# A change to a kernel

A Trainium2 kernel in Tile. Each change is traced through the code before it is run; then its result is given, and at the end why.

## The inputs

From the reference program:

~~~python
D_MODEL = 1024
BATCH = 1
SEQ = 512
DEPTH = 2
CTX_LEN = 256
GRID_W = 64
EPS = 1e-6
BRANCH_W = 512
N_BRANCH = 3
CONV_K = 4
DK_A = 128
H_A = BRANCH_W // DK_A
W_A = H_A * DK_A
CHUNK = 64
W_B = BRANCH_W
NB_B = 8
BW_B = W_B // NB_B
RGLRU_C = 8.0
DH_C = 128
H_C = BRANCH_W // DH_C
W_C = H_C * DH_C
WIN_R = 8
WIN_C = 16
QCB = 16
KCB = 32
ROPE_BASE = 10000.0
SPLIT_SIZES = (3 * W_A, W_A, 2 * H_A, 2 * H_A, W_B, W_B, 3 * W_C, W_C, N_BRANCH * D_MODEL)
N_IN = sum(SPLIT_SIZES)
kernel_name = "hybrid_gdn_rglru_natten_prefix_trunk"
_drawn_inputs = setup_inputs
def setup_inputs(seed: int = 0) -> dict:
    key = jax.random.key(seed)
    ks = jax.random.split(key, 24)
    f32 = jnp.float32
    def nrm(k, shape, s):
        return jax.random.normal(k, shape, f32) * s
    dt = jnp.exp(jax.random.uniform(ks[11], (DEPTH, 2, H_A), f32, math.log(1e-3), math.log(1e-1)))
    lam_a = jax.random.uniform(ks[19], (DEPTH, 2, W_B), f32, 0.9, 0.999) ** (1.0 / RGLRU_C)
    return {
        "x": nrm(ks[0], (BATCH, SEQ, D_MODEL), 1.0),
        "c": nrm(ks[1], (BATCH, D_MODEL), 1.0),
        "ctx": nrm(ks[2], (BATCH, CTX_LEN, D_MODEL), 1.0),
        "c_ctx": nrm(ks[3], (D_MODEL,), 1.0),
        "w_mod": nrm(ks[4], (DEPTH, D_MODEL, 3 * D_MODEL), 0.5 * D_MODEL ** -0.5),
        "b_mod": nrm(ks[5], (DEPTH, 3 * D_MODEL), 0.02),
        "g_pre": 1.0 + nrm(ks[6], (DEPTH, D_MODEL), 0.02),
        "g_post": 1.0 + nrm(ks[7], (DEPTH, D_MODEL), 0.02),
        "w_in": nrm(ks[8], (DEPTH, D_MODEL, N_IN), D_MODEL ** -0.5),
        "conv_a": nrm(ks[9], (DEPTH, CONV_K, 3 * W_A), CONV_K ** -0.5),
        "a_log": jnp.log(jax.random.uniform(ks[10], (DEPTH, 2, H_A), f32, 1.0, 16.0)),
        "dt_bias": dt + jnp.log(-jnp.expm1(-dt)),
        "onorm_a": 1.0 + nrm(ks[12], (DEPTH, DK_A), 0.02),
        "conv_b": nrm(ks[13], (DEPTH, CONV_K, W_B), CONV_K ** -0.5),
        "conv_b_bias": nrm(ks[14], (DEPTH, W_B), 0.02),
        "lru_wa": nrm(ks[15], (DEPTH, 2, NB_B, BW_B, BW_B), BW_B ** -0.5),
        "lru_ba": nrm(ks[16], (DEPTH, 2, W_B), 0.02),
        "lru_wx": nrm(ks[17], (DEPTH, 2, NB_B, BW_B, BW_B), BW_B ** -0.5),
        "lru_bx": nrm(ks[18], (DEPTH, 2, W_B), 0.02),
        "lru_lam": jnp.log(lam_a) - jnp.log1p(-lam_a),
        "rpb": nrm(ks[20], (DEPTH, H_C, 2 * WIN_R - 1, 2 * WIN_C - 1), 0.02),
        "w_branch": nrm(ks[21], (DEPTH, N_BRANCH, BRANCH_W, D_MODEL), BRANCH_W ** -0.5),
        "w_out": nrm(ks[22], (DEPTH, D_MODEL, D_MODEL), D_MODEL ** -0.5),
    }
def setup_inputs(seed=0):
    import zlib
    import numpy as np
    out = dict(_drawn_inputs(seed))
    spreads = {}
    factors = {'g_pre': 5.693,
     'g_post': 6.897,
     'a_log': 2.768,
     'onorm_a': 8.0,
     'lru_ba': 8.0,
     'lru_bx': 8.0,
     'rpb': 34.112}
    for name, (base, spread) in spreads.items():
        noise = np.random.default_rng([zlib.crc32(name.encode()), seed]).standard_normal(out[name].shape)
        drawn = base * np.exp(spread * noise) if base else spread * noise
        out[name] = __import__('jax').numpy.asarray(drawn.astype(out[name].dtype))
    for name, factor in factors.items():
        out[name] = (out[name] * factor).astype(out[name].dtype)
    return out
~~~

## The kernel

This version passes the check below. Parts that the changes do not touch are left out, as marked.

~~~python
import math
from contextlib import ExitStack
import numpy as np
import concourse.bass as bass
import concourse.tile as tile
from concourse import mybir
F32 = mybir.dt.float32
F16 = mybir.dt.float16
F32R = mybir.dt.float32r
I32 = mybir.dt.int32
AF = mybir.ActivationFunctionType
OP = mybir.AluOpType
PSUM = bass.MemoryType.PSUM
P = 128
D = 1024
KD = D // P
SEQ = 512
CTX = 256
NT = SEQ + CTX
LT = SEQ // P
TT = NT // P
DEPTH = 2
EPS = 1e-6
NH = 4
GAP = 2
FETCH = 2.0
ORDERED = {mybir.EngineType.PE, mybir.EngineType.DVE, mybir.EngineType.Activation, mybir.EngineType.Pool}
LAT = 0.2
SLACK = -0.2
FINE = ("k", "q", "v", "g")
SH = 16.0
SW = 128.0
UN = 1.0 / (SH * SW)
ORDER_F = (4, 5, 0, 1, 2, 3)
ORDER_R = (5, 4, 3, 2, 1, 0)
NEG = -1.0e30
RGLRU_C = 8.0
ATT = 1.0 / math.sqrt(128.0)
class Task:
    def __init__(self, gen, rank, at):
        self.gen, self.rank, self.at, self.gate, self.done = gen, rank, at, None, False
class Flow:
    def __init__(self):
        self.now, self.tasks = 0.0, []
        self.free, self.ready, self.used, self.near = {}, {}, {}, {}
        self.banks, self.kept, self.wire, self.ring = [None] * 5, set(), 0.0, []
        self.spent, self.touch, self.sp, self.pool = set(), {}, 0.0, []
    def spawn(self, gen, rank, delay=0.0):
        t = Task(gen, rank, self.now + delay)
        self.tasks.append(t)
        return t
# ... lines 52 to 96 left out
        end = self.free[eng] = start + us
        self.last = (start, us)
        if eng == "pool" and us > 0.25:
            self.pool = self.pool[-20:] + [(start, end)]
        for x in ins:
            self.used[x.name] = max(self.used.get(x.name, 0.0), end)
            if x.space == PSUM:
                self.touch[x.name] = (eng, end)
        for x in (aps[0], kw.get("accum_out")):
            if x is not None:
                self.ready[x.name] = end + LAT
                self.near[x.name] = eng
    def sooner(self, n, src):
        r = self.ready.get(src.name, 0.0)
        return (max(self.free.get("dve", 0.0), r) + n / 960.0 + 0.07
                < max(self.free.get("act", 0.0), r) + n / 1200.0 + 0.09)
    def fetched(self, dst, ring=False):
        at = max(self.now, self.sp)
        if ring:
            i = self.ring.index(dst.name)
            if i > 2:
                at = max(at, self.used.get(self.ring[i - 3], at))
        self.sp = at + 0.06
        self.wire = max(self.wire, at) + 4 * math.prod(dst.shape) / 357e3
        self.ready[dst.name] = self.wire + FETCH
    def slot(self):
        return len(self.ring) < 3 or self.ring[-3] in self.spent
    def freed(self, *names):
        for n in names:
            if n not in self.spent:
                yield lambda: n in self.spent
            yield self.used.get(n, 0.0) - self.now
    def product(self, dst, us):
        self.now += us
        self.ready[dst.name] = self.now + LAT
        self.near[dst.name] = "pe"
    def until(self, *tiles, slack=SLACK):
        return max(self.ready.get(t.name, 0.0) for t in tiles) - self.now - slack
    def bank_free(self, i):
        t = self.banks[i]
        if t is None:
            return 0.0
        return 1e9 if t in self.kept else self.used.get(t, self.now + 1.5)
    def room(self, n=1):
        while True:
            d = sorted(self.bank_free(i) for i in range(len(self.banks)))[n - 1] - self.now
            if d <= 0:
                return
            yield min(d, 1.0)
    def hold(self, tile_, keep):
        i = min(range(len(self.banks)), key=self.bank_free)
        self.banks[i] = tile_.name
        if keep:
            self.kept.add(tile_.name)
    def drop(self, *tiles):
        self.kept.difference_update(t.name for t in tiles)
        self.spent.update(t.name for t in tiles)
class Engine:
    def __init__(self, flow, name, eng):
        self.flow, self.name, self.eng = flow, name, eng
    def __getattr__(self, op):
        real = getattr(self.eng, op)
        def call(*args, **kw):
            self.flow.note(self.name, op, args, kw)
            return real(*args, **kw)
        return call
def ended(*tasks):
    return lambda: all(t.done for t in tasks)
def schedule(l):
    a = lambda hh: [("a", hh, w, u) for w in "kqv" for u in range(2)]
    a0, a1 = a(0), a(1)
    z = [("z", hd) for hd in range(NH)]
    kqv = [[(w, hd) for w in "kqv"] for hd in range(NH)]
    za = [("za", i) for i in range(NH)]
    s = [a0[0], z[0], a0[1], z[1], a0[2], z[2], a0[3], z[3], a0[4], kqv[0][0], a0[5]]
    s += kqv[0][1:] + kqv[1] + kqv[2]
    s += [a1[0], kqv[3][0], a1[1], kqv[3][1], a1[2], kqv[3][2], a1[3], za[0], a1[4], za[1], a1[5], ("merge",)]
    s += [("g", 2, m) for m in range(KD)] + [za[2], za[3], ("lru",)]
    s += [("zb", 0), ("xb", 0), ("xb", 1)]
    for j in range(1, 4):
        s += [("zb", j)] + [("xb", j + 1)] * (j < 3)
    s += [("g", 0, m) for m in range(KD)] + [("out",)] + [("g", 1, m) for m in range(KD)]
    return s
def chunk_of(t):
    if t[0] == "a":
        return {"q": 0, "k": 4, "v": 8}[t[2]] + 2 * t[1] + t[3]
    if t[0] == "g":
        return 40 + 8 * t[1] + t[2]
    return {"za": 12, "xb": 16, "zb": 20, "q": 24, "k": 28, "v": 32, "z": 36}[t[0]] + t[1]
def build(tc, A, out):
    nc = tc.nc
    es = ExitStack()
    fl = Flow()
    V, S, G = (Engine(fl, n, e) for n, e in (("dve", nc.vector), ("act", nc.scalar), ("pool", nc.gpsimd)))
    def pool(name, bufs=1, space=None):
        kw = {"space": space} if space is not None else {}
        return es.enter_context(tc.tile_pool(name=name, bufs=bufs, **kw))
    cons = pool("cons")
    lay = pool("lay", 2)
    wp = pool("wp", 2)
    hp = pool("hp")
    yp = pool("yp", 2)
    small = pool("small", 3)
    plat = pool("plat", 2, PSUM)
    pctx = pool("pctx", 1, PSUM)
    pot = pool("pot", 5, PSUM)
    def copy(dst, src_):
        if fl.sooner(math.prod(src_.shape[1:]), src_):
            V.tensor_copy(dst, src_)
        else:
            S.activation(dst, src_, AF.Copy)
    def mm(dst, lhsT, rhs, **kw):
        n = math.prod(rhs.shape[1:])
        nc.tensor.matmul(dst, lhsT, rhs, **kw)
        fl.product(dst, max(n, 70) * 4 / 2400.0 + 0.02 if rhs.dtype == F32 else max(n / 2400.0 + 0.004, 0.035))
    def tp(dst, src_, idt):
        nc.tensor.transpose(dst, src_, idt)
        fl.product(dst, 0.115 if src_.dtype == F32 else 0.064)
    lats, ctxs = [], []
    def lat_t(name):
        t = plat.tile([P, SEQ], F32, tag="lat", name=name)
        lats.append(t.name)
        return t
    def ctx_t(name):
        t = pctx.tile([P, CTX], F32, tag="ctx", name=name + "c")
        ctxs.append(t.name)
        return t
    def pair_t(name, wide=True):
        return lat_t(name), ctx_t(name) if wide else None
    def pst(name, shape, dt=F32, keep=False):
        t = pot.tile(shape, dt, tag="ot", name=name)
        fl.hold(t, keep)
        return t
    ident = cons.tile([P, P], F32, name="ident")
    cc = cons.tile([P, KD, 2], F32, name="cc")
    sel4 = cons.tile([P, 4], F32, name="sel4")
    def load_first():
        nc.sync.dma_start(ident, A["ident"])
        nc.sync.dma_start(cc, A["cc"])
        nc.sync.dma_start(sel4, A["sel4"])
    ident16 = cons.tile([P, P], F16, name="ident16")
    C = {}
    def raw_t(shape, name):
        t = wp.tile(shape, F32, tag="raw", name=name, bufs=3)
        fl.ring.append(t.name)
        return t
    def load_consts():
        for name, shape, dt in (("cos", [P, LT, P], F32), ("sin", [P, LT, P], F32), ("lm", [P, 2, 2, P], F16),
                                ("lmc", [P, 5, 2, 64], F16), ("bd", [P, P], F16)):
            C[name] = cons.tile(shape, dt, name=name)
            nc.sync.dma_start(C[name], A[name])
        t = raw_t([P, 5, P], "tri")
        nc.sync.dma_start(t, A["tri"])
        C["tri"] = cons.tile([P, 5, P], F32R, name="trir")
        return t
    def put_consts(t):
        V.tensor_copy(C["tri"], t)
        fl.drop(t)
        C["cum"], C["sgt"], C["ones"] = C["tri"][:, 0:2], C["tri"][:, 2:4], C["tri"][:, 4]
    def const_t(name, shape, v, dt=F32):
        t = cons.tile(shape, dt, name=name)
        V.memset(t, v)
        return t
# ... lines 260 to 262 left out
    def rsqrt(dst, v, n, tag):
        yg = small.tile([P, 2, n], F32, tag=tag + "y", name=tag + "y")
        t = small.tile([P, n], F32, tag=tag + "t", name=tag + "t")
        V.scalar_tensor_tensor(yg[:, 0].bitcast(I32), v.bitcast(I32), -0.5, magic.to_broadcast([P, n]),
                               op0=OP.mult, op1=OP.add)
        V.scalar_tensor_tensor(yg[:, 1], v, 0.5, yg[:, 0], op0=OP.mult, op1=OP.mult)
        for it in range(3):
            V.tensor_tensor(t, yg[:, 0], yg[:, 1], OP.mult)
            if it == 2:
                V.scalar_tensor_tensor(dst, t, -1.5, yg[:, 0], op0=OP.add, op1=OP.mult)
            else:
                V.scalar_tensor_tensor(yg, t[:, None, :].to_broadcast([P, 2, n]), -1.5, yg, op0=OP.add, op1=OP.mult)
    def softplus(dst, z, n, tag):
        w = small.tile([P, n], F32, tag=tag + "w", name=tag + "w", bufs=1)
        s = small.tile([P, n], F32, tag=tag + "s", name=tag + "s", bufs=1)
        q = small.tile([P, n], F32, tag=tag + "q", name=tag + "q", bufs=1)
        p = small.tile([P, n], F32, tag=tag + "p", name=tag + "p", bufs=1)
# ... lines 280 to 293 left out
    class Weights:
        def __init__(self):
            self.seq, self.raw, self.pair, self.more, self.n = [], [], [], None, 0
            for l in range(DEPTH):
                for t in schedule(l):
                    if len(t) > 1:
                        self.seq.append((A["w_in"][l, chunk_of(t)], KD, (l,) + t))
                    if t[0] == "g":
                        self.seq.append((A["w_branch"][l, t[1], t[2]], 4, (l, "b") + t[1:]))
        def load(self):
            if self.seq:
                src_, nk, key = self.seq.pop(0)
                raw = raw_t([P, nk, P], "raw")
                nc.sync.dma_start(raw, src_)
                fl.fetched(raw, True)
                self.raw.append((raw, nk, key))
        def split(self, pool_=None):
            if self.raw:
# ... lines 312 to 320 left out
                hi = (pool_ or wp).tile([P, nk, P], F16, tag="whi", name=f"whi_{key[1]}", **kw)
                lo = (pool_ or wp).tile([P, nk, P], F16, tag="wlo", name=f"wlo_{key[1]}", **kw)
# ... lines 323 to 333 left out
        def take(self, key):
            yield lambda: self.pair and self.pair[0][3]
            hi, lo, k, _ = self.pair.pop(0)
            assert k == key, (k, key)
            yield fl.until(hi)
            return hi, lo
        def ahead(self):
            def loads():
                yield fl.slot
                self.load()
            fl.spawn(loads(), 0)
            fl.spawn(self.split(), 7, 0.3)
        def widen(self, pool_):
            self.more = pool_
            if pool_ is not None:
                self.ahead()
    W = Weights()
    def seg(dst, off, w, ks, nk, xs, a, b, ahead=False):
        hi, lo = w
        for k in ks:
            for part in range(2):
                mm(dst[:, a - off:b - off], hi[:, k, :], xs(part, k, a, b), start=(k == 0 and part == 0), stop=False)
                yield 0.0
            if ahead and k == 0:
                W.ahead()
        yield fl.until(lo)
        for k in ks:
            mm(dst[:, a - off:b - off], lo[:, k, :], xs(0, k, a, b), start=False, stop=(k == nk - 1))
            yield 0.0
    def proj(nk, xs, wide, nm, key, shared=False):
        w = yield from W.take(key)
        if shared:
            yield from fl.room(1 + wide)
            lat, ctx = pst(nm, [P, SEQ], keep=True), pst(nm + "c", [P, CTX], keep=True) if wide else None
        else:
            yield from fl.freed(*lats[-2:-1])
            lat, ctx = lat_t(nm), None
        yield from seg(lat, 0, w, range(nk), nk, xs, 0, SEQ, True)
        if wide:
            if not shared:
                yield from fl.freed(*ctxs[-1:])
                ctx = ctx_t(nm)
            yield from seg(ctx, SEQ, w, range(nk), nk, xs, SEQ, NT)
        return lat, ctx
    def both(o):
        return [(p, sl) for p, sl in zip(o[::-1], (slice(SEQ, NT), slice(0, SEQ))) if p is not None]
    sc = cons.tile([P, KD, 32], F32, name="sc")
# ... lines 381 to 400 left out
    def mod_tiles(l, out_):
        out_["cond"] = lay.tile([P, KD, 3], F32, tag="cond", name=f"cond{l}")
        nc.sync.dma_start(out_["cond"], A["cond"][l])
        out_["sa"] = lay.tile([P, KD, 2], F32, tag="sa", name=f"sa{l}")
        out_["sb"] = lay.tile([P, KD, 2], F32, tag="sb", name=f"sb{l}")
    def mod_cols(l, out_, row, k0, n):
        pt = pst(f"pmt{l}", [P, n, 2, 2])
        for j in range(n):
            mm(pt[:, j].rearrange("p a b -> p (a b)"), row[:, j * P:(j + 1) * P], sel4, start=True, stop=True)
        ks = slice(k0, k0 + n)
        bias = out_["cond"][:, ks, 0:2].unsqueeze(3).to_broadcast([P, n, 2, 2])
        t = small.tile([P, 4, 2, 2], F32, tag="modt", name="modt", bufs=1)[:, :n]
        V.tensor_tensor(t, pt, bias, OP.add)
        V.tensor_scalar(out_["sb"][:, ks], t[:, :, 0], SH, None, op0=OP.mult)
        V.tensor_scalar(out_["sa"][:, ks], t[:, :, 1], 1.0, SH, op0=OP.add, op1=OP.mult)
        V.tensor_tensor(out_["sa"][:, ks], out_["sa"][:, ks],
                        out_["cond"][:, ks, 2:3].to_broadcast([P, n, 2]), OP.mult)
    def modulation(l, out_, halves, load, rowt):
        def fin(hf):
            def f(pm):
                row = rowt()
                S.activation(row, pm, AF.Copy)
                fl.drop(pm)
                yield
                mod_cols(l, out_, row, 4 * hf, 4)
            return f
        mod_tiles(l, out_)
        for hf in halves:
            yield from mod_rows(l, hf, fin(hf), load)
    def wload(l, part, k):
        raw = raw_t([P, 2, 2, 256], "wm")
        nc.sync.dma_start(raw, A["w_mod"][l, part, k])
        fl.fetched(raw, True)
        return raw
    def gate_rows(l, pp, wp_, out_, rowt):
        row = rowt()
        nc.sync.dma_start(row, A["b_gate"][l])
        def fin(pm):
            V.tensor_tensor(row, pm, row, OP.add)
            fl.drop(pm)
            gg = pp.tile([P, 2, D], F32, name="gg")
# ... lines 442 to 458 left out
        def load(l, part, i):
            t = wp_.tile([P, 2, 2, 256], F32, tag="wm", name="wm", bufs=2)
            nc.sync.dma_start(t, A["w_mod"][l, part, i])
            fl.fetched(t)
            return t
        yield from mod_rows(l, 2, fin, load, 2)
    def tile_rstd(ss, dst, scale, tag):
        v = small.tile([P, 1], F32, tag=tag + "v", name=tag + "v")
        V.scalar_tensor_tensor(v, ss, scale, eps_t, op0=OP.mult, op1=OP.add)
        rsqrt(dst, v, 1, tag)
    def normed(pp, xt, there):
        jk = pp.tile([P, 512], F16, tag="jk", name="jk")
        ss = small.tile([P, 2], F32, tag="nss", name="nss")
# ... lines 472 to 476 left out
        r = small.tile([P, 1], F32, tag="nr", name="nr")
        tile_rstd(ss[:, 0:1], r, 1.0 / D, "n")
        sq = pp.tile([P, D], F32, tag="xo", name="sq", bufs=6)
# ... lines 480 to 482 left out
    def hx(part, k, a, b):
        return st["h"][:, part, k, a:b]
    def startup(mod, firsts):
        with tc.tile_pool(name="n0", bufs=1) as pp:
            xT = pp.tile([P, KD, NT], F32, name="xT")
            h = st["h"] = hp.tile([P, 2, KD, NT], F16, tag="h", name="h0")
            xts, raws = {}, {}
            def fetch_x(ts):
                for t in ts:
                    xts[t] = pp.tile([P, D], F32, tag="xt", name="xt", bufs=TT)
                    nc.sync.dma_start(xts[t], A["xin"][t * P:(t + 1) * P, :])
                    fl.fetched(xts[t])
            def fetch_mod(q):
                for k in range(0, KD, 2):
                    raw = raws[q, k] = pp.tile([P, 2, 2, 256], F32, tag="wm", name="wm", bufs=12)
                    nc.sync.dma_start(raw, A["w_mod0"][q, k // 2])
                    fl.fetched(raw)
# ... lines 500 to 516 left out
            th = small.tile([P, KD, 2], F32, tag="modt", name="th", bufs=1)
# ... lines 518 to 523 left out
            def tiles_(ts):
                n_ = len(ts)
                ss = pp.tile([P, 4, 2], F32, tag="xss", name="xss", bufs=6)[:, :n_]
                r = pp.tile([P, 4], F32, tag="xr", name="xr", bufs=6)[:, :n_]
                for i, t in enumerate(ts):
                    yield fl.until(xts[t])
                    for n in range(2):
                        jk = pp.tile([P, 512], F16, tag="jk", name="jk")
# ... lines 532 to 546 left out
            def quarter(q, before):
# ... lines 548 to 559 left out
                row = pp.tile([P, 256], F32, tag="row", name="row")
# ... lines 561 to 581 left out
            def splits():
                for _ in range(3):
                    yield fl.until(W.raw[0][0])
                    yield from W.split(pp)
# ... lines 586 to 603 left out
    lam = cons.tile([P, DEPTH, 8], F32, name="lam")
    rate = cons.tile([P, 2 * DEPTH, 8], F32, name="rate")
    def lru_rates():
        yield fl.until(lam)
        V.tensor_scalar(lam, lam, -1.0, None, op0=OP.mult)
        flat = lambda t: t.rearrange("p a b -> p (a b)")
        yield from softplus(flat(rate[:, :DEPTH]), flat(lam), DEPTH * 8, "sp")
        V.tensor_scalar(rate[:, DEPTH:], rate[:, :DEPTH], -0.5 * RGLRU_C, None, op0=OP.mult)
        V.tensor_scalar(rate[:, :DEPTH], rate[:, :DEPTH], 0.5 * RGLRU_C, None, op0=OP.mult)
    x1 = tc.dram_tile([NT, D], F32, name="x1")
    def main():
        mod = {}
        first = yield from startup(mod, [(0,) + t for t in schedule(0)[:3]])
        for l in range(DEPTH):
            mod, first = yield from layer(l, mod, first)
    def layer(l, mod, first):
        last = l == DEPTH - 1
        ntok = SEQ if last else NT
        def zview(y, j):
            return y[:, j].rearrange("p a n -> p (a n)").bitcast(F32)
        def silu_gate(o, y, j):
            z = zview(y, j)
            for p, sl in both(o):
                S.activation(z[:, sl], p, AF.Tanh, scale=0.5 * UN)
            yield fl.until(z)
            for p, sl in both(o):
                V.scalar_tensor_tensor(z[:, sl], z[:, sl], 1.0, p, op0=OP.add, op1=OP.mult)
            fl.drop(*[p for p, _ in both(o)])
        def put_y(y, j, y32, scale):
            S.activation(y[:, j, 0, :ntok], y32[:, :ntok], AF.Copy, scale=scale)
            yield fl.until(y)
            V.scalar_tensor_tensor(y[:, j, 1, :ntok], y32[:, :ntok], scale, y[:, j, 0, :ntok],
                                   op0=OP.mult, op1=OP.subtract)
        def conv_in(pp, o, nm, bufs):
            b = pp.tile([P, NT + 8], F32, tag="cbuf", name="cb" + nm, bufs=bufs)
            for a0, a1 in ((0, 2), (2 + SEQ, 4 + SEQ), (4 + NT, 5 + NT)):
                G.memset(b[:, a0:a1], 0.0)
            scale = UN if nm == "b" else 0.5 * UN
            if o[1] is not None:
                S.activation(b[:, 4 + SEQ:4 + NT], o[1], AF.Copy, scale=scale)
            S.activation(b[:, 2:2 + SEQ], o[0], AF.Copy, scale=scale)
            fl.drop(*[p for p, _ in both(o)])
            return b
        def conv4(pp, b, n, wt, j, bias, nm, bufs):
            c = pp.tile([P, NT + 8], F32, tag="cout", name="co" + nm, bufs=bufs)
            S.activation(c[:, :n], b[:, :n], AF.Identity, scale=wt[:, j, 0:1], bias=bias)
            yield fl.until(c)
            for k in range(1, 4):
                V.scalar_tensor_tensor(c[:, :n], b[:, k:k + n], wt[:, j, k:k + 1], c[:, :n],
                                       op0=OP.mult, op1=OP.add)
                yield fl.until(c)
            return c
        def ld(name, shape, src_ap, dt=F32, bufs=2):
            t = lay.tile(shape, dt, tag=name, name=f"{name}{l}", bufs=bufs)
            nc.sync.dma_start(t, src_ap)
            return t
        def bc(name, n):
            a = A[name]
            return bass.AP(tensor=a.tensor, offset=a.offset + l * n, ap=[[0, P], [1, n]])
# ... lines 663 to 670 left out
        wah = lay.tile([P, KD, 16], F16, tag="wah", name=f"wah{l}", bufs=1)
        wal = lay.tile([P, KD, 16], F16, tag="wal", name=f"wal{l}", bufs=1)
        gst = lay.tile([P, 2, TT, 2, NH], F32R, tag="gst", name=f"gst{l}")
        egc = lay.tile([P, 2, 2, TT, NH], F32, tag="egc", name=f"egc{l}")
        bst = lay.tile([P, TT, 2, NH], F32, tag="bst", name=f"bst{l}")
        def decays():
# ... lines 677 to 689 left out
            bet = small.tile([P, TT, 8], F32, tag="bet", name="bet", bufs=1)
            S.activation(bet, pab[:, :, 0:8], AF.Exp, scale=-UN)
            zal = small.tile([P, TT, 8], F32, tag="zal", name="zal", bufs=1)
# ... lines 693 to 696 left out
            gal = small.tile([P, TT, 8], F32, tag="gal", name="gal", bufs=1)
# ... lines 698 to 702 left out
            gh = small.tile([P, TT, 8], F32R, tag="gh", name="gh", bufs=1)
# ... lines 704 to 720 left out
        def load_lw(j):
            t = rp.tile([P, 4, P], F32, tag="lw", name="lw", bufs=2)
            nc.sync.dma_start(t, A["lru_w"][l, j])
            fl.fetched(t)
            return t
        def rg_core(pp, yb, j, lwr, b, before):
            xb = yield from conv4(pp, b, NT + GAP, cvb, j, cvbb[:, j:j + 1], "b", 3)
            yield lambda: sum(xfree) == j
            xh = pp.tile([P, NT + GAP], F16, tag="xh", name="xh")
            xl = pp.tile([P, NT + GAP], F16, tag="xl", name="xl")
# ... lines 731 to 734 left out
            lw = [pp.tile([P, 4, P], F16, tag=f"lw{i}", name=f"lw{i}", bufs=2) for i in range(2)]
# ... lines 736 to 740 left out
            aa = pp.tile([P, 2, NT], F32, tag="aa", name="aa")
            zz = pp.tile([P, 2, NT], F32, tag="zz", name="zz")
            ix = pp.tile([P, 2, NT], F32, tag="ix", name="ix")
            xsegs = ((0, SEQ, 0), (SEQ, NT, SEQ + GAP))
            for d in range(2):
                tr = pp.tile([P, NT], F32, tag="tr", name="tr")
                ti = pp.tile([P, NT], F32, tag="ti", name="ti")
# ... lines 748 to 776 left out
            for d in range(2):
                hh = pp.tile([P, NT], F32, tag=("tr", "ti")[d], name="hh")
# ... lines 779 to 799 left out
        BLK = (0, 8, 24, 32)
        NAT = "p (r n c) -> p r n c"
        ROWS, COLS = "p (r g c) -> p r g c", "p (g r c) -> p r g c"
        attn_bias, biases, tables = [], [], [(hd, i) for hd in range(NH) for i in range(3)]
        def load_bias(pp):
            if tables:
                hd, i = tables.pop(0)
                t = pp.tile([P, 512], F32, tag="bias", name="bias", bufs=2)
                nc.sync.dma_start(t, A["rpb"][l, hd, :, i, :])
                fl.fetched(t)
                biases.append(t)
        def attn_block(pp, hd, n, q, kk, vt, y32, z):
# ... lines 812 to 822 left out
            pr = pp.tile([P, 512], F32, tag="pr", name="pr", bufs=2)
            sm = small.tile([P, 4], F32, tag="st", name="st")
# ... lines 825 to 838 left out
            ptt = pp.tile([P, 4, P], F32, tag="ptt", name="ptt", bufs=2)
# ... lines 840 to 847 left out
        def attn_ctx(pp, q, kk, vt, y32, z):
# ... lines 849 to 852 left out
            sm = small.tile([P, 8], F32, tag="st2", name="st2")
# ... lines 854 to 856 left out
            pr = pp.tile([P, 2, 256], F32, tag="pr", name="pr", bufs=2)
# ... lines 858 to 871 left out
            ptt = pp.tile([P, 2, 256], F32, tag="ptt", name="ptt", bufs=2)
# ... lines 873 to 879 left out
        def attn_core(pp, yc, hd, q, kk, vv, before):
            yield before
            yield fl.until(vv)
            vt = pp.tile([P, 10, P], F32, tag="vt", name="vt")
# ... lines 884 to 891 left out
            y32 = pp.tile([P, ntok], F32, tag="y32", name="y32")
# ... lines 893 to 904 left out
            yield fl.until(yc)
        def merge_in(mp, mg, br, m, o, t, first_, final, before):
            yield before
            for p, sl in both(o):
                V.scalar_tensor_tensor(mg[:, m, sl] if first_ else t[:, sl], t[:, sl], 1.0, p,
                                       op0=OP.add, op1=OP.mult)
            fl.drop(*[p for p, _ in both(o)])
            if not first_:
                yield fl.until(t)
                G.tensor_tensor(t[:, :ntok] if final else mg[:, m, :ntok], mg[:, m, :ntok], t[:, :ntok], OP.add)
            if final:
                yield fl.until(t)
                pair = mg[:, m, :].bitcast(F16)
                S.activation(pair[:, :ntok], t[:, :ntok], AF.Copy, scale=0.5 / SW)
                yield fl.until(mg)
                V.scalar_tensor_tensor(pair[:, ntok:], t[:, :ntok], 0.5 / SW, pair[:, :ntok],
                                       op0=OP.mult, op1=OP.subtract)
                merged[m] = fl.free["dve"] + LAT
        HALF = [P, 2, P]
        cbufs = []
        def tok(t_):
            return slice(t_ * P, (t_ + 1) * P)
        def at(t_):
            return lambda u: t_[:, u, :]
        HALVES = (slice(0, 64), slice(64, P))
        def mm2(name, lhs, rhs, more=(), keep=False, n=P):
            o = pst(name, [P, 2, n], keep=keep)
            terms = ((lhs, rhs),) + tuple(more)
            for u in range(2):
                for i, (a, b) in enumerate(terms):
                    mm(o[:, u, :], a(u), b(u), start=i == 0, stop=i == len(terms) - 1)
            return o
        def gdn_prep(gp, which, hl, b, half, state, before):
# ... lines 938 to 965 left out
            ss = small.tile([P, TT], F32, tag="lss", name="lss")
            r = small.tile([P, TT], F32, tag="lr", name="lr")
            tmp = gp.tile([P, LT, P], F32, tag="gm0", name="rope")
            sw = "p t (g two q) -> p (t g) two q"
            for i in (1, 0):
                for t in range(i * cut, (i + 1) * cut):
                    jk = small.tile([P, P], F16, tag="jk", name="jk", bufs=1)
# ... lines 973 to 1003 left out
        def gdn_half(gp, hh):
            half = {"hh": hh, "preps": [], "reads": []}
            for n in ("qT", "kT"):
                half[n] = gp.tile([P, 2, ntok if n == "qT" else NT], F32, tag=n, name=n)
            for n in ("kt", "vt"):
                half[n] = gp.tile([P, 2, TT, P], F32, tag=n, name=n)
            half["oa"] = gp.tile([P, 2, LT if last else TT, P], F32, tag="oa", name="oa", bufs=2)
            return half
# ... lines 1012 to 1024 left out
        def gdn_chunks(gp, half):
            oa = half["oa"]
            no = LT if last else TT
            ss = small.tile([P, 2, TT], F32, tag="oss", name="oss")
# ... lines 1029 to 1034 left out
            def finish():
                yield ended(*chains)
                for t in half["qks"]:
                    cbufs.remove(t.name)
                r = small.tile([P, 2, TT], F32, tag="orr", name="orr")
                yield fl.until(ss)
                V.tensor_scalar(ss, ss, 1.0 / P, EPS, op0=OP.mult, op1=OP.add)
                rsqrt(r.rearrange("p a b -> p (a b)"), ss.rearrange("p a b -> p (a b)"), 2 * TT, "on")
                V.tensor_tensor(oa[:, :, :no, :], oa[:, :, :no, :],
                                r[:, :, :no].unsqueeze(3).to_broadcast([P, 2, no, P]), OP.mult)
                yield fl.until(oa)
            return fl.spawn(finish(), 2)
        def gdn_direction(gp, half, d):
# ... lines 1048 to 1055 left out
            def gtile(tag, bufs=1, dt=F32):
                return gp.tile(HALF, dt, tag=f"{tag}{d}", name=tag, bufs=bufs)
            def want(s):
                return not (last and s < 2)
            def pre():
                yield ended(dcy, *preps[:4])
                for s in range(TT):
# ... lines 1063 to 1106 left out
                    if fresh:
                        kk = half["kk"][t_] = gp.tile(HALF, F32, tag="kks", name="kks", bufs=4)
                        S.activation(kk, pkk, AF.Copy)
                        if want(s):
                            if i == len(half["qks"]):
                                half["qks"].append(gp.tile([P, 3, 2, P], F32, tag="cbuf", name="qks", bufs=2))
# ... lines 1113 to 1133 left out
            def inverse(e):
                def gtile(tag, bufs=1, dt=F16, shape=HALF):
                    return gp.tile(shape, dt, tag=f"{tag}{d}{e}", name=tag, bufs=bufs)
# ... lines 1137 to 1139 left out
                for s in range(e, TT, lanes):
                    yield lambda: done["pre"] > s
                    lh, ll = aheads[s][3:5]
                    Y = gtile("Y", 2)
# ... lines 1144 to 1151 left out
                    X = gtile("X", shape=[P, 2, 2, 64])
                    for hs_ in HALVES:
                        copy(X[hs_], px[hs_, :, None, hs_].to_broadcast([64, 2, 2, 64]))
                    for n in range(5):
# ... lines 1156 to 1163 left out
                        if n < 4:
                            X = gtile("X", shape=[P, 2, 2, 64])
# ... lines 1166 to 1169 left out
                            Y = diag[1]
                            for hs_ in HALVES:
                                copy(Y[hs_, :, hs_], py[hs_, :, hs_])
                        else:
                            X = diag[0]
# ... lines 1175 to 1179 left out
                            Y = gtile("Y", 2)
# ... lines 1181 to 1188 left out
                    X = gtile("X")
                    copy(X, px)
                    py = mm2("py", at(ip), at(Y))
                    Y = gtile("Y", 2)
# ... lines 1193 to 1206 left out
            def add(t_, p, col=None):
# ... lines 1208 to 1223 left out
                if half["left"][t_] == 0:
                    yield fl.until(oa)
                    for u in range(2):
                        jk = small.tile([P, P], F16, tag="jk", name="jk", bufs=1)
# ... lines 1228 to 1283 left out
        def gdn_out(mp, half, ya, u, before):
# ... lines 1285 to 1289 left out
            y32 = mp.tile([P, NT], F32, tag="y32", name="y32")
# ... lines 1291 to 1300 left out
        def out_weights(pp, out_):
            wo = out_["wo"] = pp.tile([P, 2, KD, D], F16, name="wo")
            def load(k):
                raw = raw_t([P, D], f"rwo{l}_{k}")
                nc.sync.dma_start(raw, A["w_out"][l, k])
                fl.fetched(raw, True)
                return raw
            def put(k, raw):
                yield fl.until(raw)
                S.activation(wo[:, 0, k, :], raw, AF.Copy, scale=SW)
                yield fl.until(wo)
                V.scalar_tensor_tensor(wo[:, 1, k, :], raw, SW, wo[:, 0, k, :], op0=OP.mult, op1=OP.subtract)
                fl.drop(raw)
# ... lines 1314 to 1321 left out
        def out_tail(pp, t, py, xt, gg, h, nmod, before):
            jk = pp.tile([P, 512], F16, tag="jk", name="jk")
            ss = small.tile([P, 2], F32, tag="nss", name="nss")
# ... lines 1325 to 1329 left out
            r = small.tile([P, 1], F32, tag="nr", name="nr")
            tile_rstd(ss[:, 0:1], r, 1.0 / D, "n")
            yield lambda: len(turned) >= t - 2
            xo = pp.tile([P, D], F32, tag="xo", name="xo", bufs=6)
# ... lines 1334 to 1360 left out
            for q in range(2):
                yield fl.until(pts[q])
                hxs.append(pp.tile([P, 4, P], F32, tag="hx", name="hx", bufs=3))
# ... lines 1364 to 1373 left out
        def out_tiles(pp, mg, wo, gg, nmod):
            tails, order = {}, range(LT if last else TT)
            h = None if last else hp.tile([P, 2, KD, NT], F16, tag="h", name=f"h{l + 1}")
            for i, t in enumerate(order):
# ... lines 1378 to 1385 left out
                xt = pp.tile([P, D], F32, tag="xt", name="xt", bufs=2)
# ... lines 1387 to 1403 left out
        with ExitStack() as layer_:
            gps, ats, rgs, sps = (ExitStack() for _ in range(4))
            gp = gps.enter_context(tc.tile_pool(name=f"gd{l}", bufs=1, side="right", reuse_waits="tile"))
            ap = ats.enter_context(tc.tile_pool(name=f"at{l}", bufs=1, reuse_waits="tile"))
            dcy = fl.spawn(decays(), 1)
            halves = [gdn_half(gp, 0), None]
            yc = yp.tile([P, 4, 2, NT], F16, tag="y", name=f"yc{l}")
            ya = yb = mp = mg = rp = op = None
            core = lambda: True
            side = iter(())
            outs, qk, gates, sums = [], {}, {}, {}
            opening, need = False, None
            for tkn in schedule(l):
                kind = tkn[0]
                if kind == "merge":
                    yield core
                    ats.close()
                    mp = layer_.enter_context(tc.tile_pool(name=f"mg{l}", bufs=1, reuse_waits="tile"))
                    mg = mp.tile([P, KD, ntok], F32, name="mg")
                    rowt = lambda: mp.tile([P, NT], F32, tag="y32", name="row")[:, :512]
# ... lines 1424 to 1432 left out
                if kind == "out":
                    for need in side:
                        if need is not None:
                            yield fl.until(need)
                    need = None
                    yield core
                    rgs.close()
                    op = layer_.enter_context(tc.tile_pool(name=f"op{l}", bufs=1, side="right", reuse_waits="tile"))
                    side = out_weights(op, nxt)
                    continue
                if kind == "za" and ya is None:
                    ya = yp.tile([P, 4, 2, NT], F16, tag="y", name=f"ya{l}")
                if kind == "g":
                    if need is not None:
                        yield fl.until(need)
                    need = next(side, None)
                if kind == "xb" and tkn[1]:
                    lwr = load_lw(tkn[1])
                if kind in ("xb", "zb") and rp is not None:
                    if need is not None:
                        yield fl.until(need)
                    need = next(side, None)
                wide = kind in ("k", "v", "xb") or (kind == "a" and tkn[2] != "q") or not last
                o = first.pop(0) if first else (yield from proj(KD, hx, wide, "_".join(map(str, (l,) + tkn)),
                                                                (l,) + tkn))
                if kind == "zb" and yb is None:
                    yb = yp.tile([P, 4, 2, NT], F16, tag="y", name=f"yb{l}")
                if opening and kind == "xb":
                    opening = False
                    yield ended(*outs)
                    gps.close()
                    ggp = layer_.enter_context(tc.tile_pool(name=f"gg{l}", bufs=1, side="right", reuse_waits="tile"))
                    sp = sps.enter_context(tc.tile_pool(name=f"sp{l}", bufs=1, reuse_waits="tile"))
                    layer_.callback(sps.close)
                    W.widen(sp)
                    rp = rgs.enter_context(tc.tile_pool(name=f"rg{l}", bufs=1, side="right", reuse_waits="tile"))
                    side = gate_rows(l, ggp, rp, nxt, rowt)
                if kind == "a":
                    if halves[tkn[1]] is None:
                        yield ended(*halves[0]["chains"])
                        halves[1] = gdn_half(gp, 1)
                    yield from gdn_front(gp, halves[tkn[1]], tkn[2], tkn[3], o)
                elif kind in ("z", "za", "zb"):
                    gates[tkn] = fl.spawn(silu_gate(o, {"z": yc, "za": ya, "zb": yb}[kind], tkn[1]), 6)
                elif kind == "k":
                    if tkn[1] == 0:
                        load_bias(ap)
                        load_bias(ap)
                    qk["k"] = ap.tile([P, NT], F32, tag="kk", name="kk", bufs=2)
                    S.activation(qk["k"][:, SEQ:], o[1], AF.Copy, scale=UN)
                    S.activation(qk["k"][:, :SEQ].rearrange(COLS, g=8, r=8), o[0].rearrange(ROWS, g=8, r=8), AF.Copy,
                                 scale=UN)
                    fl.drop(*o)
                elif kind == "q":
                    yield core
                    q = qk["q"] = ap.tile([P, ntok], F32, tag="q", name="q")
                    if not last:
                        S.activation(q[:, SEQ:], o[1], AF.Copy, scale=UN * ATT)
                    S.activation(q[:, :SEQ].rearrange("p (n r c) -> p r n c", n=4, r=8),
                                 o[0].rearrange("p (r n c) -> p r n c", n=4, r=8), AF.Copy, scale=UN * ATT)
                    fl.drop(*[p for p, _ in both(o)])
                elif kind == "v":
                    vv = ap.tile([P, NT], F32, tag="vv", name="vv")
                    S.activation(vv[:, SEQ:], o[1], AF.Copy, scale=UN)
                    S.activation(vv[:, :SEQ].rearrange(COLS, g=8, r=8), o[0].rearrange(ROWS, g=8, r=8), AF.Copy, scale=UN)
                    fl.drop(*o)
                    core = ended(fl.spawn(attn_core(ap, yc, tkn[1], qk["q"], qk["k"], vv, core), 4))
                elif kind == "xb":
                    if tkn[1] == 0:
                        lwr = load_lw(0)
                    b = conv_in(rp, o, "b", 2)
                    core = ended(fl.spawn(rg_core(rp, yb, tkn[1], lwr, b, core), 4))
                elif kind == "g":
                    br, m = tkn[1:]
                    t = mp.tile([P, NT], F32, tag="mt", name="mt", bufs=2)
                    for p, sl in both(o):
                        S.activation(t[:, sl], p, AF.Tanh, scale=0.5 * UN)
                    fl.drop(*[p for p, _ in both(o)])
                    if need is not None:
                        yield fl.until(need)
                    need = next(side, None)
                    y = (ya, yb, yc)[br]
                    o = yield from proj(4, lambda part, k, a, b: y[:, k, part, a:b], not last, f"b{l}_{br}_{m}",
                                        (l, "b", br, m), br != 2)
                    sums[m] = fl.spawn(merge_in(mp, mg, br, m, o, t, br == 2, br == 1,
                                                ended(*([sums[m]] if m in sums else []))), 5)
                    if m == KD - 1:
                        for need in side:
                            if need is not None:
                                yield fl.until(need)
                        need = None
            if not last:
                W.ahead()
            yield ended(*nxt["puts"])
            h, tails = yield from out_tiles(op, mg, nxt["wo"], nxt["gg"], nxt)
            if last:
                yield ended(*tails.values())
                return None, None
            st["h"], st["src"] = h, x1
            ws = []
            for tkn in schedule(l + 1)[:3]:
                ws.append((yield from W.take((l + 1,) + tkn)))
            W.widen(None)
            ks = range(KD)
            yield from fl.freed(*lats[-2:], *ctxs[-1:])
            os_ = [pair_t("f0"), (lat_t("f1"), pst("f1c", [P, CTX], keep=True))]
            yield ended(*[tails[t] for t in range(LT)])
            for o, w in zip(os_, ws):
                yield from seg(o[0], 0, w, ks, KD, hx, 0, SEQ)
            yield from fl.room(2)
            os_.append((pst("f2", [P, SEQ], keep=True), pst("f2c", [P, CTX], keep=True)))
            yield from seg(os_[2][0], 0, ws[2], ks, KD, hx, 0, SEQ)
            for t in range(LT, TT):
                yield ended(tails[t])
                for o, w in zip(os_, ws):
                    yield from seg(o[1], SEQ, w, ks, KD, hx, t * P, (t + 1) * P)
                    if t == TT - 1 and w is ws[0]:
                        W.load()
                        fl.spawn(W.split(), 7)
            W.load()
        return nxt, os_
    with tc.manual_schedule(engines=ORDERED):
        fl.spawn(main(), 9)
        fl.run()
    es.close()
_N = np.arange
def _constants():
    f32 = np.float32
    c = {"ident": np.eye(P, dtype=f32)}
    c["sel4"] = np.zeros((P, 4), f32)
    c["selg"] = np.zeros((P, 2, 2, P), f32)
    for s in range(2):
        for n in range(2):
            c["sel4"][64 * n + s, 2 * n + s] = c["sel4"][64 * n + 32 + s, 2 * n + s] = 1.0
            c["selg"][64 * n + s, n, s] = c["selg"][64 * n + 32 + s, n, s] = 1.0
    inv = (f32(10000.0) ** (-_N(32, dtype=f32) / f32(32))).astype(f32)
    pos = _N(SEQ)
    cs, sn = np.zeros((SEQ, P), f32), np.zeros((SEQ, P), f32)
    for half, p_ in enumerate((pos // 64, pos % 64)):
        ang = p_.astype(f32)[:, None] * inv
        o = 64 * half
        cs[:, o:o + 32] = cs[:, o + 32:o + 64] = np.cos(ang)
        sn[:, o:o + 32], sn[:, o + 32:o + 64] = -np.sin(ang), np.sin(ang)
    c["cos"] = cs.reshape(LT, P, P).transpose(1, 0, 2)
    c["sin"] = sn.reshape(LT, P, P).transpose(1, 0, 2)
    r, q = _N(P)[:, None], _N(P)[None, :]
    c["tri"] = np.stack([r <= q, r >= q, r > q, r < q, r == r + 0 * q], 1).astype(f32)
    lm = np.zeros((P, 7, 2, P), np.float16)
    for n in range(7):
        b = 1 << n
        low = (r // (2 * b) == q // (2 * b)) & ((r & b) != 0) & ((q & b) == 0)
        lm[:, n, 0] = (r == q) * 1.0 - low
        lm[:, n, 1] = (r == q) * 1.0 - low.T
    c["lm"] = lm[:, (0, 6)]
    half = np.arange(P)[:, None] // 64 * 64 + np.arange(64)
    c["lmc"] = lm[np.arange(P)[:, None], 1:6, :, half].transpose(0, 2, 3, 1)
    c["bd"] = (r // 64 == q // 64).astype(np.float16)
    return c
def _layout(i):
    a = {k: np.asarray(v) for k, v in i.items()}
    L = DEPTH
    o = {}
    o["xin"] = np.concatenate([a["x"][0], a["ctx"][0]], 0)
    o["cc"] = np.stack([a["c"][0].reshape(KD, P), a["c_ctx"].reshape(KD, P)], -1).transpose(1, 0, 2)
# ... lines 1597 to 1643 left out
def kernel(**inputs):
# ... lines 1645 to 1648 left out
    for name, v in _layout(inputs).items():
        arrays[f"in_{name}"] = v
        aps[name] = nc.dram_tensor(f"in_{name}", v.shape, mybir.dt.from_np(v.dtype), kind="ExternalInput").ap()
    out = nc.dram_tensor("out_x", (SEQ, D), F32, kind="ExternalOutput").ap()
# ... lines 1653 to 1657 left out
~~~

## The check

Each version is built for the chip and then run in the instruction-level simulator with its race detector on. The run must end, and the outputs must be finite and agree with the reference within bounds. A version can fail by a data race, a semaphore race, a deadlock, NaN or inf, wrong values, a read of memory that it has not written, or a refusal by the build. The simulator fills memory that was never written with NaN and refuses most reads of bytes that still belong to an earlier tile. Tile gives a tile its slot at its first write; tiles of one tag take their slots in the order in which the code first writes them, while other ready work may be reordered; a deadlock over slots is found when the kernel is built.

## Change 1, to the kernel above

~~~diff
--- before.py
+++ after.py
@@ -175,7 +175,8 @@
     s += [("zb", 0), ("xb", 0), ("xb", 1)]
     for j in range(1, 4):
         s += [("zb", j)] + [("xb", j + 1)] * (j < 3)
-    s += [("g", 0, m) for m in range(KD)] + [("out",)] + [("g", 1, m) for m in range(KD)]
+    s += [("g", 0, m) for m in range(KD)] + [("g", 1, m) for m in range(2)] + [("out",)]
+    s += [("g", 1, m) for m in range(2, KD)]
     return s
 def chunk_of(t):
     if t[0] == "a":
@@ -1512,6 +1513,8 @@
                         yield fl.until(need)
                     need = next(side, None)
                     y = (ya, yb, yc)[br]
+                    if br == 1:
+                        yield core
                     o = yield from proj(4, lambda part, k, a, b: y[:, k, part, a:b], not last, f"b{l}_{br}_{m}",
                                         (l, "b", br, m), br != 2)
                     sums[m] = fl.spawn(merge_in(mp, mg, br, m, o, t, br == 2, br == 1,
~~~

### Trace

1. Hunk 1 (`schedule`): `("out",)` moves from before all eight `("g", 1, m)` tokens to between m=1 and m=2. It affects the closing of `rp`, the opening of `op`, and which generator `side` names. Hunk 2 (g branch of `layer`): for br == 1, `yield core` is added between the gate projection and the branch projection. It emits no instruction and adds no tile or operand.

2. Does the weight stream still match? `Weights.__init__` appends only `if len(t) > 1`, so `("out",)` adds nothing. The g order is still g0 m=0..7, then g1 m=0..7, each followed by its `"b"` key. `assert k == key` in `take` sees the same sequence. The first three tokens, used for `startup` and the next layer, are untouched.

3. Who writes `yb` before g1 reads it? The branch rhs is `y[:, k, part, a:b]` with `y = (ya, yb, yc)[1]`. Previously the out arm's `yield core` stood ahead of g1 m=0. Now g1 m=0 and m=1 run before that arm. At g1 m=0, `core` is `ended` of the `rg_core` spawned for j=3. Each such task received the previous `core` as its `before`. The new `yield core` precedes `proj(4, ...)`, so the matmuls reading `yb` are emitted after the cores end, and Tile tracks the reads. The stores inside `rg_core` are left out, but its completion is the same condition that guarded them before. For m=2..7 the condition is already true. Closed by the added line.

4. Can the new wait hang? At that point the gate result `o` came from `lat_t`/`ctx_t`, and `fl.drop` was already called after the Tanh. The branch projection has not yet called `pst(..., keep=True)`, so main holds no kept pot bank. Earlier g0 branch banks are dropped by `merge_in`, whose `before` is the m-matching br 2 merge. `rg_core` waits on `sum(xfree) == j` and its inputs; its `lwr` for j=3 was loaded at the xb token. Nothing printed makes it depend on main's next projection.

5. Does the extra tile `t` held across the wait matter? Tag `mt` has two slots. Counting g0 m=6 and m=7 as the previous pair, g1 m=0 takes the slot of m=6. That slot is released by the merge of m=6: a DVE multiply and a Pool add. Its matmuls were already emitted before m=7's projection. During g0 the same tile rotation already proceeds alongside `rg_core`. The merge waits on PE output and its earlier sum, not on the new Tanh.

6. Which generator do the two moved tokens pull? At g0 m=7 the test `m == KD - 1` is true and `for need in side` exhausts `gate_rows`, then sets `need = None`. At g1 m=0 and m=1 `next(side, None)` returns None four times, so no `until` is reached with a bad value. At out, the drain is empty, `yield core` is already true, and `rgs.close()` runs.

7. Are any `rp` tiles used after its close? `gate_rows` is exhausted, the `rg_core` tasks have ended, and `load_lw` is called only from xb tokens, all earlier. The g1 tokens use `mp`, `W`, and PSUM only. `op` opens on the right after the close, as before, with both pools under `reuse_waits="tile"`. No space is added.

8. Is `out_weights` finished in time? It had 16 pulls in g1; now six tokens give 12. At g1 m=7 the drain loop exhausts whatever remains, so all its loads and tasks exist before `yield ended(*nxt["puts"])`, and `out_tiles` reads `nxt["wo"]` after that.

9. Does a late drain strain the three-slot `raw` ring? `load` calls `raw_t`, and `put` drops the raw after two reads. `W.ahead` waits for `fl.slot`, meaning `ring[-3]` is spent. If eight weights fit within 12 pulls, the drain adds no load. Otherwise remaining loads bunch at m=7. The pull body of `out_weights` and the capacity rule in `split` are left out, so a cycle between a queued `put` and an unsplit weight cannot be excluded. Nothing printed shows one.

10. Do merged outputs change? `merge_in` for br 1 still receives `final` true, chains on `sums[m]`, and writes `mg` in the same order. `out_tiles` runs after all tokens.

11. The riskiest access is the read of `yb` by g1 m=0 ahead of the out arm; the added `yield core` closes it. The residual risk is a slot deadlock from the later weight loads. The forecast is that the version passes.

Verdict before the run: it passes the check (chance of passing: 86 in 100).

### Result

The version passed the check.

## Why change 1 passed

A near version produced NaN or inf:

~~~text
NonfiniteError: yb1_19313 has 991 nan elements, 1.51214599609375%
~~~

From that version to this one:

~~~diff
--- before.py
+++ after.py
@@ -1514,4 +1514,6 @@
                     need = next(side, None)
                     y = (ya, yb, yc)[br]
+                    if br == 1:
+                        yield core
                     o = yield from proj(4, lambda part, k, a, b: y[:, k, part, a:b], not last, f"b{l}_{br}_{m}",
                                         (l, "b", br, m), br != 2)
~~~

The riskiest access is the branch projection of `("g", 1, 0)`, whose moving operand is `y[:, k, part, a:b]` with `y` equal to `yb`. In the kernel before the change the `out` arm stood ahead of every g1 token, and its `yield core` made the last `rg_core` end first. Hunk 1 puts two g1 tokens before that arm. Hunk 2 supplies the same wait directly before `proj(4, ...)`.

The near version differs only by lacking that wait, and its message names `yb1`, the second layer's tile. The message does not name the reading instruction, but the early projection is the likely one: 991 over 0.0151214599609375 is 65536, which is 128 × 512, the size of one rhs slice in layer 1.

The bytes were probably not unwritten. `zview` bitcasts `y[:, j]` to F32, and `silu_gate` keeps the gate there until F16 values replace it. Read as F16, random low halves would be NaN about once in 32, or about 1.56 percent of all elements, close to the printed 1.51.

The deciding rule comes from the code: the order in which generators emit instructions sets which value a read gets. Tile keeps the emitted order of conflicting accesses, so a projection emitted before the final write reads the old contents.

On a chip. No chip run of this version is shown, and a pass in the simulator leaves that open.

The trace in hindsight. The forecast was right. Step 3 decided it: the added `yield core` stands before the first matmul that reads `yb`, and the near run shows the need for it. Step 7 is false in "The g1 tokens use `mp`, `W`, and PSUM only": they also read `yb`, a tile of `yp`, and, through `hx`, `st["h"]`, a tile of `hp`. That does not disturb its conclusion, since neither is in `rp`. The counts hold: two pulls per token, so four before `out`, 12 after it, and 16 before the change. Steps 3, 4, 8 and 9 leaned on left-out bodies of `rg_core`, `out_weights` and `split`. The pass settles step 9's open doubt for this build: no deadlock arose from the later weight loads.

To carry over. When a token that contains a wait is moved later in a generator schedule, list the reads that now come before it and check that each has its own wait. This matters most where the tile holds other data under a bitcast until its final write.
